# A change to a kernel

A Trainium2 kernel in raw Bass. Each change is traced through the code before it is run; then its result is given, and at the end why.

## The inputs

From the reference program:

~~~python
D_MODEL = 1024
BATCH = 1
SEQ = 512
DEPTH = 2
D_NSA = 512
D_LRU = 512
D_CONV = 512
D_MIX = D_NSA + D_LRU + D_CONV
HEAD_DIM = 64
N_HEADS = D_NSA // HEAD_DIM
N_KV = 2
N_REP = N_HEADS // N_KV
KV_W = N_KV * HEAD_DIM
L_CMP = 32
S_CMP = 16
CMP_HIDDEN = 256
L_SLC = 64
K_SEL = 16
WINDOW = 512
Q_BLOCK = 128
N_BRANCH = 3
ROPE_THETA = 10000.0
LRU_BLOCKS = 8
LRU_BLOCK_W = D_LRU // LRU_BLOCKS
LRU_CONV = 4
LRU_C = 8.0
CONV_K = 31
EPS = 1e-6
NEG = -1e30
FORCE = 1e4
COL_SIZES = (D_NSA, KV_W, KV_W, KV_W, KV_W, KV_W, KV_W, N_HEADS * N_BRANCH,
             D_NSA, D_LRU, D_LRU, D_CONV, D_CONV, D_CONV)
N_IN = D_NSA * 2 + KV_W * 6 + N_HEADS * N_BRANCH + D_LRU * 2 + D_CONV * 3
GRID_W = 64
MEM_LEN = 256
NEG_2 = -1e30
A_HEADS = 8
A_KV_HEADS = 2
B_HEADS = 8
B_KV_HEADS = 2
B_WINDOW = 128
C_HEADS = 8
C_Q_RANK = 256
C_KV_RANK = 128
C_NOPE = 64
C_ROPE = 32
C_V = 64
D_HEADS = 8
D_WIN_R = 8
D_WIN_C = 16
X_HEADS = 4
X_HEAD_DIM = 128
IN_AB = sum(AB_SIZES)
def setup_inputs(seed=0):
    out = dict(first_inputs(seed))
    for name, value in second_inputs(seed + 1).items():
        if name != "x":
            out[name + "_2"] = value
    return out
def setup_inputs(seed=0):
    import zlib
    import numpy as np
    out = dict(_drawn_inputs(seed))
    spreads = {}
    factors = {'norm_g': 3.485,
     'b_gate': 8.0,
     'cmp_pos': 8.0,
     'lru_b_a': 8.0,
     'lru_b_i': 8.0,
     'conv_dw_b': 3.587,
     'conv_ln_g': 6.511,
     'conv_ln_b': 7.163,
     'g_mix_2': 3.475,
     'g_qa_2': 8.0,
     'g_ka_2': 8.0,
     'sink_b_2': 64.0,
     'g_cq_2': 8.0,
     'g_ckv_2': 8.0,
     'rpb_d_2': 6.407,
     'g_xq_2': 7.287,
     'g_mem_2': 4.42}
    for name, (base, spread) in spreads.items():
        noise = np.random.default_rng([zlib.crc32(name.encode()), seed]).standard_normal(out[name].shape)
        drawn = base * np.exp(spread * noise) if base else spread * noise
        out[name] = __import__('jax').numpy.asarray(drawn.astype(out[name].dtype))
    for name, factor in factors.items():
        out[name] = (out[name] * factor).astype(out[name].dtype)
    return out
~~~

## The kernel

This version passes the check below. Parts that the changes do not touch are left out, as marked.

~~~python
from contextlib import ExitStack
import numpy as np
import concourse.bass as bass
from concourse import mybir
F32 = mybir.dt.float32
F32R = mybir.dt.float32r
I32 = mybir.dt.int32
ALU = mybir.AluOpType
ACT = mybir.ActivationFunctionType
AX = mybir.AxisListType
P = 128
T = 512
NT = T // P
# ... lines 14 to 16 left out
HD = 64
N_CMP = 31
CMP_PAD = 32
# ... lines 20 to 63 left out
    def __init__(self, part, kind, idx, weight, layer, col, chunks, operand, width=P, cols=T, twice=False, stat=None):
        self.part, self.kind, self.idx, self.weight, self.layer = part, kind, idx, weight, layer
# ... lines 66 to 69 left out
        if kind in HEAD_KINDS:
# ... lines 71 to 77 left out
def plan():
# ... lines 79 to 99 left out
    for l in range(LAYERS):
# ... lines 101 to 109 left out
        else:
# ... lines 111 to 118 left out
            for kind, i in LATENT_ORDER:
                query = kind in ("uq", "qc")
                add(("C", 0), kind, i, "w_uq_2" if query else "w_ukv_2", 0, 0, 2 if query else 1, ("cq",) if query else ("ckv",))
                first, wide, heads = {"uq": (HD, 96, 4), "qc": (0, 96, 2), "kc": (0, P, 2), "vc": (HD, P, 2)}[kind]
# ... lines 123 to 160 left out
PARAMS += [(("lru_lam", 0), 4), (("lru_lam", 1), 4), (("g_qa", 0), 1), (("g_ka", 0), 1), (("sink", 0), 8), (("g_cq", 0), 2), (("g_ckv", 0), 1),
           (("final_g", 0), 8), (("g_final", 0), 8)]
PARAM_AT = {}
_at = 0
for _name, _w in PARAMS:
# ... lines 166 to 172 stand in the diff
N_CONST = N_EXTRA = 0
for _name, _w in CONSTS:
    CONST_AT[_name] = (N_CONST, _w)
    N_CONST += _w
for _name, _w in EXTRA:
    EXTRA_AT[_name] = (N_EXTRA, _w)
    N_EXTRA += _w
def build(nc, stream, x_in, mem_in, pos_in, par_in, const_in, extra_in, lruw_in, bias_in, out, counts):
    STRIPS, PIECES, _ = plan()
    new = {}
    first_pass = counts is None
    with ExitStack() as ctx:
# ... lines 185 to 191 left out
        def mark(topic, key=None, by=1):
            seen = new.setdefault(topic, {})
            seen["#"] = seen.get("#", 0) + by
            assert key is None or key not in seen, (topic, key)
            if key is not None:
                seen[key] = seen["#"]
            return sem(topic), by
        def after(topic, key=None):
            if key is None:
                return sem(topic), new[topic]["#"]
            if first_pass:
                return sem(topic), 1
            return sem(topic), counts[topic][key]
# ... lines 205 to 218 left out
        sin_t = sb("sin_t", [P, T])
        ybuf = sb("ybuf", [P, 12, T])
        rstd = sb("rstd", [P, T])
        vz = sb("vz", [P, 4, NT, HD])
        vcz = sb("vcz", [P, NT, 2, HD])
        gates = sb("gates", [P, NT, 24])
# ... lines 225 to 233 left out
        def tmp(i, n=T):
            return temp[:, i * T:i * T + n]
# ... lines 236 to 239 left out
        def strip_bank(n):
            return bank[2 if n == 2 else 7 if n in LAST_GATE.values() else n % 2]
        bank = [ctx.enter_context(nc.psum_tensor(f"bank{i}", [P, T], F32)) for i in range(8)]
        def C(name):
            a, w = CONST_AT[name]
            return consts[:, a:a + w]
# ... lines 246 to 248 left out
        ident = C("ident")
# ... lines 250 to 296 left out
        def tiles(part):
# ... lines 298 to 301 left out
            if kind == "NSA":
                for j in range(4):
                    for i, br in [(None, 0)] + [(i, br) for i in range(NT) for br in (1, 2)]:
                        for r in range(2):
                            h = j + 4 * r
                            rows = slice(HD * r, HD * r + HD)
# ... lines 308 to 322 left out
            elif kind in ("A2", "B2", "C2", "D2"):
# ... lines 324 to 326 left out
                for j, i in order:
                        for r in range(2):
                            h = j + 4 * r if kind in ("A2", "B2") else 2 * j + r
                            qs = slice(P * i, P * i + P)
                            rows = slice(HD * r, HD * r + HD)
                            ks, mask, sink, scale, yc, more = slice(0, T), None, None, HD ** -0.5, j, None
                            if kind in ("A2", "B2"):
# ... lines 334 to 336 left out
                                if kind == "B2":
                                    lo, hi = max(0, i - 1), min(NT, i + 2)
                                    ks = slice(P * lo, P * hi)
# ... lines 340 to 343 left out
                            elif kind == "C2":
                                quarter = 32 * (2 * (j % 2) + r)
                                quarter = slice(quarter, quarter + 32)
                                q, v = [a[rows, qs] for a in latent("qc", j)], h
                                k = [a[rows, ks] for a in latent("kc", j)]
                                more = [a[quarter, qs] for a in latent("rope", j // 2)], [a[quarter, ks] for a in latent("rope", 2)]
                                scale = 96 ** -0.5
                            else:
                                q = qk(side_hi, side_lo, j, rows, qs)
                                v, kchunk, yc = h, 4 + j, 4 + j
                                mask = bias_t[:, h, 0 if i == 0 else 1, :]
                            if kind != "C2":
                                k = qk(side_hi, side_lo, kchunk, rows, ks)
                            nk = ks.stop - ks.start
                            pv = [vz_of(v)[:, ks.start // P + b, :] for b in range(nk // P)]
                            half, y, chunks = i % 2, ybuf[:, yc, P * (i - 1):P * (i + 1)], [yc]
                            if kind == "C2":
                                half, y, chunks = j % 2, ybuf[:, j - 1:j + 1, qs], [j - j % 2, j - j % 2 + 1]
                            size = 4
                            if kind == "D2":
                                size, half = 2, 0
                                q = [near_queries(a[rows, j, :], i) for a in (side_hi, side_lo)]
                                k = [near_keys(a[rows, kchunk, :], i) for a in (side_hi, side_lo)]
                                nk, pv, y = 2 * P, [vz_of(v)[:, b, :] for b in near_blocks(i)], near_out(ybuf[:, yc, :], i)
                            out.append(dict(q=q, k=k, more=more, nk=nk, mask=mask, scale=scale, sink=sink, gate=None, pv=pv, cmp=False, r=r,
                                            size=size, pos=2 * half + r, width=HD, y=y, near=i, chunks=chunks,
                                            qs=slice(P * half, P * half + P), start=True, stop=True))
            else:
                for pair in range(2):
                    for i in range(NT):
                        for r in range(2):
                            h = 2 * pair + r
                            qs = slice(P * i, P * i + P)
                            q = qk(side_hi, side_lo, h, slice(0, P), qs)
                            k = qk(side_hi, side_lo, 4 + pair, slice(0, P), slice(MEM * r, MEM * r + MEM))
                            out.append(dict(q=q, k=k, nk=MEM, mask=None, scale=P ** -0.5, sink=None, gate=None, cmp=False, r=r,
                                            pv=[vx[:, h, b, :] for b in range(MEM // P)], size=2, pos=r, width=P, start=True, stop=True,
                                            y=ybuf[:, 2 * pair:2 * pair + 2, qs], chunks=[2 * pair, 2 * pair + 1]))
# ... lines 382 to 387 left out
        vz2 = ybuf[:, 8:10, :].rearrange("p a b -> p (a b)").rearrange("p (v b d) -> p v b d", v=4, b=NT)
        vx = ybuf[:, 8:10, :].rearrange("p a b -> p (a b)").rearrange("p (h b d) -> p h b d", h=4, b=2)
        def extra(name):
            a = {"rotc": 0, "band": P, "colmask": P + 384}[name]
            return extra_sb[:, a:a + EXTRA_AT[name][1]]
        sq, sq_sum = [acc[:, 0, :], acc[:, 1, :]], acc[:, 2, :]
        mem_sq, mem_sq_sum = [tmp(0, MEM), tmp(1, MEM)], tmp(2, MEM)
        u_lru, xc, la2, li, la = tmp(0, T + 3), temp[:, T + 8:2 * T + 8], temp[:, 2 * T + 8:3 * T + 8], \
            temp[:, 3 * T + 8:4 * T + 8], temp[:, 4 * T + 8:5 * T + 8]
# ... lines 397 to 403 stand in the diff
        hid = temp[:, 8 * T:8 * T + 124].rearrange("p (c n) -> p c n", c=2)
        vcr = temp[:, 8 * T + 124:8 * T + 186]
        kcr = temp[:, 8 * T + 186:8 * T + 248]
        gsb = temp[0:24, 9 * T:10 * T]
        hs, hm, vcb = [tmp(6), tmp(7)], tmp(5), tmp(9)
        krb = ybuf[:, 10, :]
        E = [tmp(i) for i in range(E_RING)]
        PT = [tmp(E_RING), tmp(E_RING + 1), tmp(E_RING + 2), rstd[:, :]]
        gbuf = [tmp(0), tmp(1)]
        upb, actf = tmp(2), tmp(3)
        mstd = tmp(5, MEM)
        def col(i):
# ... lines 416 to 430 stand in the diff
                return [(extra("rotc"), "krope")]
            return []
        UNITS = []
        for s in sorted(STRIPS, key=lambda s: (s.n + 3, 1) if s.kind in ("qn", "kn") else (s.n + 1, 0)):
            s.units = []
            for u in rope_units(s):
                s.units.append(len(UNITS))
                UNITS.append(u)
        PROGRAM = [("tables",)]
        for l in range(LAYERS):
            PROGRAM += [("norm", ("h1", l), "norm_g", l), ("strips", ("A", l)), ("strips", ("B", l)), ("end",),
# ... lines 442 to 445 left out
        for l in range(LAYERS):
# ... lines 447 to 449 left out
            else:
                PROGRAM += [("norm", ("h2", l), "g_mix", l)]
                PROGRAM += [("strips", ("DN", 0)), ("end",), ("attend", ("D2", 0)),
                            ("strips", ("C", 0)), ("end",), ("mem", l), ("attend", ("C2", 0))]
# ... lines 454 to 466 left out
        for part, name in FACTOR.items():
# ... lines 468 to 477 left out
        for s in STRIPS:
            if s.stat is not None:
                SOURCE.setdefault(s.stat, {})[s.idx] = s.n
        def op_free(name, c):
            kind, l = name
            if name in (("h1", 1), ("h2", 0)):
                i = 0 if kind == "h1" else 1
                return STRIPS[part_range(STRIPS, ("OUT", i))[-1]].pieces[0] if c < 4 else last_of(part_range(STRIPS, ("PW", i))[-1])
            if name == ("h2", 1):
                return last_of(part_range(STRIPS, ("FF", 0, 1))[-1])
# ... lines 488 to 520 left out
        held, turned = {}, {}
# ... lines 522 to 530 left out
                    held[t["bank"]] = at_tile
# ... lines 532 to 569 left out
        def last_of(n):
            return STRIPS[min(n, len(STRIPS) - 1)].pieces[-1]
# ... lines 572 to 634 left out
        def RAW(n):
            return raws[n % 4] if STRIPS[n].part[0] == "AB" else raw[n % 2]
# ... lines 637 to 706 left out
        def _(sp):
            sp.dma_start(par[:, :], par_in).then_inc(*mark("par_in", 0, 16))
            def load(p):
                q = PIECES[p]
                at, m, w = q.at, q.m, q.w
                if p >= RAW_RING:
                    last = p - RAW_RING
                    sp.wait_ge(*after("weights_used" if PIECES[last].whole else split_topic(last), last))
# ... lines 715 to 723 left out
            sp.dma_start(ybuf[:, 1, :].bitcast(I32), pos_in.partition_broadcast(P)).then_inc(*mark("pos_in", 0, 16))
            def swap_rows(n):
                u = STRIPS[n].units[0]
                sp.wait_ge(*after("head_normed" if STRIPS[n].kind in ("qn", "kn") else "strip_taken", n))
                if UNITS[u - 2][0] is None:
                    sp.wait_ge(*after("roped", u - 2))
                for a in range(0, P, 32):
                    b = a + 32 if a % HD == 0 else a - 32
                    sp.dma_start(swapped[u % 2][a:a + 32, :], RAW(n)[b:b + 32, :]
                                 ).then_inc(*mark(f"swapped{u % 2}", u if a == 96 else None, 16))
            swaps = {}
            rng = part_range(STRIPS, ("AB", 0))
            for u in range(len(UNITS)):
                for s in STRIPS[rng[0]:rng[-1] + 1]:
                    if u in s.units:
                        m = s.n + 2 if s.kind in ("qn", "kn") else s.n
                        swaps.setdefault(min(last_of(m) + 10, last_of(rng[-1]) + 8), []).append(s.n)
# ... lines 741 to 744 left out
            for c in range(DC):
                sp.wait_ge(*after("y_out", c))
                sp.dma_start(out[P * c:P * c + P, :], ybuf[:, c, :]).then_inc(*mark("stored", c, 16))
            sp.wait_ge(*after("stored"))
        @block.tensor
        def _(pe):
# ... lines 751 to 754 left out
            def warm(dst, count):
                for _ in range(count):
                    pe.matmul(bank[dst][:, :], ident, C("causal"), start=True, stop=True)
            def factor_sum(name):
# ... lines 759 to 762 left out
                for i in range(nt):
                    ins = pe.matmul(bank[7][:, at + i:at + i + 1], total[:, P * i:P * i + P], C("ones")[:, 0:1], start=True, stop=True)
# ... lines 765 to 767 left out
            def factor_spread(name):
                _, _, nt, _, _, r, _ = sums_of(name)
                pe.wait_ge(*after("factor", name))
                for i in range(nt):
                    ins = pe.matmul(bank[7][:, P * i:P * i + P], r[:, i:i + 1].to_broadcast([P, P]), ident, start=True, stop=True)
                ins.then_inc(*mark("factor_spread", name))
            def first_spread():
                _, _, nt, _, _, r, _ = sums_of(("first", 0))
                pe.wait_ge(*after("factor", ("first", 0)))
                for i in range(nt):
                    ins = pe.matmul(bank[5][:, P * i:P * i + P], r[:, i:i + 1].to_broadcast([P, P]), ident, start=True, stop=True)
                ins.then_inc(*mark("first_spread", 0))
            def strip(n, fresh, between, held=None):
                s = STRIPS[n]
                if held is not None:
# ... lines 783 to 788 stand in the diff
                    if s.whole:
                        pe.wait_ge(*after(f"weights_in{p % RAW_RING}", p))
                    else:
                        pe.wait_ge(*after(split_topic(p), p))
                    for k in range(k0, k0 + m):
                        if k in between:
                            between[k]()
                        if fresh and s.operand[0] == "cmp":
# ... lines 797 to 801 left out
                        cols = slice((k - k0) * w, (k - k0) * w + w)
# ... lines 803 to 807 left out
                        if k == k0 + m - 1:
                            ins.then_inc(*mark("weights_used", p))
                        yield k
            def side(n):
# ... lines 812 to 815 left out
                if s.n in TURNS:
                    src, _ = turn_src(s)
# ... lines 818 to 822 left out
                    for b in range(s.cols // P):
                        dst = bank[4 + s.turn % 2]
                        ins = pe.transpose(dst[:, P * b:P * b + P], src[:, P * b:P * b + P], ident)
                    ins.then_inc(*mark("v_turned", s.turn))
                if s.kind == "cmp2" and s.idx == 1:
                    pe.wait_ge(*after("strip_taken", n))
                    for g in range(2):
                        ins = pe.transpose(bank[6][0:N_CMP, HD * g:HD * g + HD], vcr[0:HD, N_CMP * g:N_CMP * g + N_CMP], ident[0:HD, 0:HD])
                    ins.then_inc(*mark("vc_turned", s.layer[0]))
                if s.kind == "g":
                    l = s.layer
                    pe.wait_ge(*after("gates_sig", l))
                    for i in range(NT):
                        ins = pe.transpose(bank[6][:, 24 * i:24 * i + 24], gsb[:, P * i:P * i + P], ident[0:24, 0:24])
                    ins.then_inc(*mark("gates_turned", l))
            def rotate(n):
# ... lines 839 to 845 stand in the diff
                        pe.wait_ge(*after("rope_taken", u - 1))
                    pe.matmul(bank[3][:, :], rot, rope_src(s), start=True, stop=True).then_inc(*mark("rotated", u))
            def head_sum(n):
                s = STRIPS[n]
                w = head_sums(n)[0]
                ones = C("halves")[:, 0:P:HD] if w == 2 else C("ones")[:, 0:1]
# ... lines 852 to 856 left out
                for i in range(NT):
                    for p in parts:
                        ins = pe.matmul(bank[2][:, w * i:w * i + w], hs[p % 2][:, P * i:P * i + P], ones, start=(p == parts[0]), stop=(p == n))
                ins.then_inc(*mark("head_sum", n))
            def late(n):
# ... lines 862 to 877 left out
                for i in range(NT):
                    for e in range(w):
                        f = r[:, w * i + e:w * i + e + 1].to_broadcast([P, P // w])
                        ins = pe.matmul(bank[6][P // w * e:P // w * e + P // w, P * i:P * i + P], f, ident, start=True, stop=True)
# ... lines 882 to 891 left out
            def attend(part):
                ts, between = ATT[part], extras(part)
                steps = DRAIN[part[0]]
                def free_banks(tiles_of):
                    for t in tiles_of:
                        if t["held"] is not None:
# ... lines 898 to 1057 left out
        def _(act):
            state = {"split": 0}
            def split_to(p_end):
                while state["split"] <= min(p_end, len(PIECES) - 1):
# ... lines 1062 to 1067 left out
                    if BEFORE_IN_SLOT[p] is not None:
                        act.wait_ge(*after("weights_used", BEFORE_IN_SLOT[p]))
                    act.activation(w_hi[:, j, 0:m * w], w_raw[:, p % RAW_RING, 0:m * w], ACT.Copy
                                   ).then_inc(*mark("weights_high", p))
            def high(name, k, src, scale=1.0):
                act.activation(operand(name, k)[0], src, ACT.Copy, scale=scale).then_inc(*mark("operand_high", (name, k)))
            def square(name, c, src):
# ... lines 1075 to 1077 left out
                act.activation(total if c == 0 else buf[c % 2], src, ACT.Square).then_inc(*mark("squares", (name, c)))
            def norm(name, g, l, last):
# ... lines 1080 to 1091 left out
                if name not in SOURCE:
                    split_to(last_of(first_strip(name) + 1))
                    for c in range(DC):
                        square(name, c, x_t[:, c, :])
            def high_of(name, c):
                if op_free(name, c) is not None:
                    act.wait_ge(*after("weights_used", op_free(name, c)))
# ... lines 1099 to 1109 left out
            def factor_copy(name):
                _, _, nt, _, _, _, _ = sums_of(name)
                act.wait_ge(*after("factor_spread", name))
                act.activation(mstd if name[0] == "mem" else rstd[:, :], bank[7][:, 0:P * nt], ACT.Copy).then_inc(*mark("factor_in", name))
            def evac(n):
                s = STRIPS[n]
                k = s.kind
                if k in ("z_lru", "z_conv", "z_nsa"):
                    c = s.idx + {"z_nsa": 0, "z_lru": 4, "z_conv": 8}[k]
                    act.wait_ge(*after("strip_taken", n))
                    act.activation(ybuf[:, c, :], ybuf[:, c, :], ACT.Silu).then_inc(*mark("z_silu", n))
                elif k == "glu_b":
                    act.wait_ge(*after("strip_taken", n))
                    act.activation(gb, gb, ACT.Sigmoid).then_inc(*mark("glu_sig", n))
# ... lines 1124 to 1129 stand in the diff
                        act.wait_ge(*after("head_sum", n - 1 if k == "ckv" else n - 2))
                    act.activation(hs[n % 2], HN(n), ACT.Square).then_inc(*mark("head_squares", n))
                elif k == "cmp1":
                    kv, c = s.idx
                    act.wait_ge(*after("strip_taken", n))
                    act.activation(hid[:, c, :], hid[:, c, :], ACT.Silu).then_inc(*mark("cmp_silu", (s.layer, c)))
# ... lines 1136 to 1138 left out
                elif k == "resid" and s.stat is not None:
                    act.wait_ge(*after("strip_taken", n))
                    if s.stat == ("h2", 0):
# ... lines 1142 to 1144 left out
                        act.activation(x, x, ACT.Copy, scale=PR("final_g", 0, s.idx)).then_inc(*mark("x_gained", s.idx))
# ... lines 1146 to 1154 left out
                elif k == "cmp2" and s.idx == 0:
                    act.wait_ge(*after("strip_taken", n))
                    act.activation(kc_hi[:, :, 0:N_CMP], kcr.rearrange("p (g n) -> p g n", g=2), ACT.Copy
                                   ).then_inc(*mark("kc_high", s.layer[0]))
                elif k in ("qd", "kd", "xq", "xk"):
                    act.wait_ge(*after("strip_taken", n))
                    hi, _ = direct(s)
                    act.activation(hi, raw[n % 2][:, 0:s.cols], ACT.Copy).then_inc(*mark("direct_high", n))
                elif k == "uq":
                    act.wait_ge(*after("weights_used", last_of(n)))
                    act.activation(RAW(n), bank[n % 2][:, :], ACT.Copy).then_inc(*mark("latent_raw", n))
                elif k == "vc":
                    act.wait_ge(*after("weights_used", last_of(n)))
                    act.activation(turn_src(s)[0], bank[n % 2][:, :], ACT.Copy).then_inc(*mark("latent_raw", n))
                elif k in ("qc", "kc"):
                    act.wait_ge(*after("weights_used", last_of(n)))
                    act.activation(latent(k, s.idx)[0], bank[n % 2][:, :], ACT.Copy).then_inc(*mark("direct_high", n))
# ... lines 1172 to 1177 left out
            def side(n):
# ... lines 1179 to 1183 left out
                if s.kind not in ("qn", "kn", "uq"):
                    roped(n)
            def roped(n):
                s = STRIPS[n]
                for u in s.units:
                    dst = UNITS[u][1]
                    if isinstance(dst, int):
                        act.wait_ge(*after("roped", u))
                        act.activation(side_hi[:, dst, :], rr, ACT.Copy).then_inc(*mark("roped_high", u))
                    elif dst[0] == "latent":
                        act.wait_ge(*after("roped", u))
                        act.activation(latent("rope", s.idx)[0], rr2[s.idx], ACT.Copy).then_inc(*mark("roped_high", u))
# ... lines 1196 to 1203 left out
            def late(n):
# ... lines 1205 to 1211 left out
                if s.kind == "u_lru":
# ... lines 1213 to 1220 left out
                    act.activation(la2, gate_r, ACT.Exp, scale=sp16n[:, k:k + 1]).then_inc(*mark("lru_a", (l, c)))
                    act.wait_ge(*after("lru_a", (l, c)))
                    act.activation(gate_r, gate_r, ACT.Tanh, scale=sp8[:, k:k + 1]).then_inc(*mark("lru_th", (l, c)))
            def attend(part):
                ts, between = ATT[part], extras(part)
                def exps(t):
                    a = t["a"]
                    if t["cmp"]:
                        if t["r"] == 1:
                            act.wait_ge(*after("cmp_shifted", a))
                            e = pair_rows(t | {"a": a - 1})
                            act.activation(e, e, ACT.Exp, scale=t["scale"]).then_inc(*mark("exps", a))
# ... lines 1233 to 1237 left out
                    act.activation(e, e, ACT.Exp, bias=m, scale=-1.0, accum_out=total).then_inc(*mark("exps", a))
                    if t["sink"] is not None:
                        act.activation(sinks, t["sink"], ACT.Exp, bias=m).then_inc(*mark("sinks", a))
                def copy(t):
# ... lines 1242 to 1246 left out
                    act.activation(PT[a % PT_RING][:, 0:n], bank[t["turn"]][:, 0:n], ACT.Copy).then_inc(*mark("probs_copied", a))
# ... lines 1248 to 1300 left out
            def sines():
                act.wait_ge(*after("angles", 0))
                act.activation(sin_t[:, :], ybuf[:, 2, :], ACT.Sin).then_inc(*mark("sines", 0))
                act.activation(cos_t[:, :], ybuf[:, 3, :], ACT.Sin).then_inc(*mark("sines", 1))
# ... lines 1305 to 1309 left out
            for at, step in enumerate(PROGRAM):
                kind = step[0]
                if kind == "tables":
                    act.wait_ge(*after("lam_abs", 0))
                    act.activation(small[:, 8:16], small[:, 0:8], ACT.Exp, scale=-1.0).then_inc(*mark("lam_exp", 0))
# ... lines 1315 to 1368 left out
        def _(dve):
            state = {"split": 0}
            def settle(ins):
                ins.then_inc(*mark("dve_step"))
                dve.wait_ge(*after("dve_step"))
# ... lines 1374 to 1455 left out
            def evac(n):
# ... lines 1457 to 1460 left out
                dve.wait_ge(*after("weights_used", last_of(n)))
                src = strip_bank(n)
                if k in ("z_lru", "z_conv", "z_nsa"):
                    c = s.idx + {"z_nsa": 0, "z_lru": 4, "z_conv": 8}[k]
                    scaled(n, ybuf[:, c, :]).then_inc(*mark("strip_taken", n))
# ... lines 1466 to 1487 left out
                elif k in ("q", "k_s", "k_w", "k_c", "qr", "kr", "krope"):
                    scaled(n, RAW(n)).then_inc(*mark("strip_taken", n))
                elif k == "uq":
                    dve.wait_ge(*after("latent_raw", n))
                    dve.tensor_tensor(rr2[s.idx], src[:, :], cos_t[:, :], ALU.mult).then_inc(*mark("strip_taken", n))
# ... lines 1493 to 1500 left out
                elif k == "cmp1":
                    dve.tensor_copy(hid[:, s.idx[1], :], src[:, 0:62]).then_inc(*mark("strip_taken", n))
                elif k == "cmp2":
                    l = s.layer[0]
                    if s.idx == 0:
                        dve.tensor_copy(kcr, src[:, 0:62]).then_inc(*mark("strip_taken", n))
# ... lines 1507 to 1513 left out
                    else:
                        dve.tensor_copy(vcr, src[:, 0:62]).then_inc(*mark("strip_taken", n))
                elif k == "pw2":
                    c = 8 + s.idx
                    dve.tensor_tensor(ybuf[:, c, :], src[:, :], ybuf[:, c, :], ALU.mult).then_inc(*mark("strip_taken", n))
                elif k == "resid":
                    dve.tensor_tensor(x_t[:, s.idx, :], src[:, :], x_t[:, s.idx, :], ALU.add).then_inc(*mark("strip_taken", n))
# ... lines 1521 to 1534 left out
                elif k in ("qc", "kc"):
                    hi, lo = latent(k, s.idx)
                    dve.wait_ge(*after("direct_high", n))
                    dve.tensor_tensor(lo, src[:, :], hi.bitcast(F32), ALU.subtract).then_inc(*mark("strip_taken", n))
# ... lines 1539 to 1549 left out
            def head_factor(n):
                w, size, v, r, t = head_sums(n)
                dve.wait_ge(*after("head_sum", n))
                dve.tensor_scalar(v, bank[2][:, 0:NT * w], 1.0 / size, EPS, ALU.mult, ALU.add).then_inc(*mark("head_mean", n))
# ... lines 1554 to 1575 left out
            def side(n):
# ... lines 1577 to 1589 left out
                if s.kind == "resid" and s.stat is not None:
# ... lines 1591 to 1596 left out
                if n in TURNS:
                    i, heads = s.turn, turn_src(s)[1]
                    dve.wait_ge(*after("v_turned", i))
                    src = bank[4 + i % 2]
                    if heads is None:
                        ins = dve.tensor_copy(vx[:, s.idx, :, :].rearrange("p a b -> p (a b)"), src[:, 0:MEM])
                    else:
                        src = src[:, :].rearrange("p (b d) -> p b d", b=NT)
                        for r, v in enumerate(heads):
                            ins = dve.tensor_copy(vz_of(v), src[:, :, HD * r:HD * r + HD])
# ... lines 1607 to 1610 left out
                if s.kind == "cmp2" and s.idx == 1:
                    dve.wait_ge(*after("vc_turned", s.layer[0]))
                    for b in range(NT):
                        ins = dve.tensor_copy(vcz[CMP_PAD * b:CMP_PAD * b + N_CMP, b, :, :], bank[6][0:N_CMP, 0:P].rearrange("p (g d) -> p g d", g=2))
                    settle(ins)
                if s.kind == "g":
                    l = s.layer
                    dve.wait_ge(*after("gates_turned", l))
                    settle(dve.tensor_copy(gates[:, :, :].rearrange("p i g -> p (i g)"), bank[6][:, 0:NT * 24]))
                    g0 = gates[:, 0, :].rearrange("p (h b) -> p h b", b=3)[:, :, 0]
                    dve.tensor_scalar(g0, g0, C("cmp_any"), None, ALU.mult)
            def scale_bias(h):
                b = bias_t[:, h, :, :].rearrange("p e (a r c) -> p (e a) r c", a=2, r=GRID_ROWS)
                m = extra("colmask").rearrange("p (a c) -> p a c", a=4)
                for a in range(4):
                    ins = dve.scalar_tensor_tensor(out=b[:, a], in0=b[:, a], scalar=float(HD) ** 0.5, in1=m[:, a].unsqueeze(1).to_broadcast([P, GRID_ROWS, SPAN]),
                                                   op0=ALU.mult, op1=ALU.add)
                settle(ins)
            def rope(n):
# ... lines 1630 to 1640 stand in the diff
                            dve.wait_ge(*after("extra_in", "colmask"))
                    to = rr2[s.idx] if s.kind == "uq" else rr if dst != "krope" else krb
                    ins = dve.tensor_tensor(rt[:, :], turned[:, :], sin[:, :], ALU.mult)
                    if s.kind == "uq":
                        ins.then_inc(*mark("rope_taken", u))
                    else:
                        settle(ins)
                        dve.tensor_tensor(to[:, :], src[:, :], cos[:, :], ALU.mult).then_inc(*mark("rope_taken", u))
                    dve.wait_ge(*after("rope_taken", u))
                    dve.tensor_tensor(to[:, :], to[:, :], rt[:, :], ALU.add).then_inc(*mark("roped", u))
                    dve.wait_ge(*after("roped", u))
                    if isinstance(dst, int):
                        dve.wait_ge(*after("roped_high", u))
                        settle(dve.tensor_tensor(side_lo[:, dst, :], rr, side_hi[:, dst, :].bitcast(F32), ALU.subtract))
                    elif dst == "cmp":
                        cmp_blocks(s.layer, 0)
            def later(n):
                s = STRIPS[n]
                if s.kind == "uq":
                    hi, lo = latent("rope", s.idx)
                    dve.wait_ge(*after("roped_high", s.units[0]))
# ... lines 1662 to 1670 left out
            def last(n):
                s = STRIPS[n]
                if s.kind == "u_lru":
# ... lines 1674 to 1678 left out
                    dve.tensor_tensor(ybuf[:, 4 + c, :], gate_i, ybuf[:, 4 + c, :], ALU.mult).then_inc(*mark("lru_out", (l, c)))
# ... lines 1680 to 1684 left out
            def cmp_blocks(l, kv):
                if kv == 1:
                    dve.wait_ge(*after("weights_used", last_of(cmp_strip(l, 0, 1))))
                pos = PR("cmp_pos", l, 32 * kv, 32).rearrange("p (a k) -> p a k", a=2)
                dst = cmpf[:, 0:992].rearrange("p (k g n) -> p k g n", k=16, g=2)
                for g in range(2):
                    for odd in range(2):
                        rows = slice(HD * g, HD * g + HD)
                        src = (rr, vcb)[kv][rows, :].rearrange("p (n k a) -> p k a n", k=8, a=2)
                        for part in range(2):
                            ks = slice(8 * part, 8 * part + 8)
                            ins = dve.tensor_tensor(dst[HD * odd:HD * odd + HD, ks, g, :], src[:, :, odd, part:part + N_CMP],
                                                    pos[rows, odd, ks].unsqueeze(2).to_broadcast([HD, 8, N_CMP]), ALU.add)
                ins.then_inc(*mark("cmp_blocks", (l, kv)))
            def attend(part):
                ts, between = ATT[part], extras(part)
                def maxed(t):
# ... lines 1702 to 1706 left out
                    if t["cmp"]:
                        dve.tensor_tensor(e, x, t["mask"], ALU.add).then_inc(*mark("maxed", a))
                        if t["r"] == 1:
                            dve.wait_ge(*after("maxed", a))
                            first = t | {"a": a - 1}
                            rows, tops = pair_rows(first), pair_sums(first)[1].rearrange("p (r b) -> p r b", r=2)
                            dve.tensor_reduce(tops, rows, AX.X, ALU.max).then_inc(*mark("cmp_topped", a))
# ... lines 1714 to 1717 left out
                        ins = dve.tensor_scalar(e, x, -t["scale"], None, ALU.mult, ALU.min, accum_out=MX(a))
# ... lines 1719 to 1723 left out
                def normed(pair):
# ... lines 1725 to 1731 left out
                    if t["cmp"]:
                        rows, parts = pair_rows(t), total.rearrange("p (r b) -> p r b", r=2)
# ... lines 1734 to 1815 left out
            def extra_stage(kind, l, c=None):
                if kind == "split":
                    low(l, c, mixed(l, c))
                elif kind == "ln_mean":
                    dve.wait_ge(*after("ln_sum", l))
                    dve.tensor_scalar(LN_MEAN, bank[7][:, 0:NT], 1.0 / 512, None, ALU.mult).then_inc(*mark("ln_mean", l))
# ... lines 1822 to 1824 left out
                elif kind == "ln_factor":
                    dve.wait_ge(*after("ln_var", l))
                    dve.tensor_scalar(LN_V, bank[7][:, 0:NT], 1.0 / 512, EPS, ALU.mult, ALU.add).then_inc(*mark("ln_mean_square", l))
# ... lines 1828 to 1868 left out
                settle(dve.tensor_scalar(ang, ang, C("inv_freq"), None, ALU.mult))
# ... lines 1870 to 1954 left out
        def _(pool):
            def settle(ins):
                ins.then_inc(*mark("pool_step"))
                pool.wait_ge(*after("pool_step"))
# ... lines 1959 to 1985 left out
            def attend(part):
                groups, l = groups_of(part), part[1]
                def shifted(pair):
                    a = pair[1]["a"]
                    pool.wait_ge(*after("cmp_topped", a))
                    rows, tops = pair_rows(pair[0]), pair_sums(pair[0])[1].rearrange("p (r b) -> p r b", r=2)
                    pool.tensor_tensor(rows, rows, tops.unsqueeze(3).to_broadcast([P, 2, NT, CMP_PAD]), ALU.subtract).then_inc(*mark("cmp_shifted", a))
                def scaled(pair):
# ... lines 1994 to 1996 left out
                    if t["cmp"]:
                        rows, parts = pair_rows(t), total.rearrange("p (r b) -> p r b", r=2)
# ... lines 1999 to 2001 left out
                    for r, t in enumerate(pair):
                        e = E[t["a"] % E_RING][:, 0:t["nk"]]
                        if t["gate"] is not None:
                            ins = pool.tensor_scalar(e, e, total[:, r:r + 1], t["gate"], ALU.mult, ALU.mult)
                        else:
                            ins = pool.tensor_scalar(e, e, total[:, r:r + 1], C("ones")[:, 0:1], ALU.mult, ALU.mult)
# ... lines 2008 to 2010 left out
                for s in range(steps_of(part)):
                    now, behind = in_group(groups, s), in_group(groups, s - 1)
                    for p in range(2):
                        for pair in behind[p:p + 1]:
                            scaled(pair)
                        for pair in now[p:p + 1]:
                            if pair[0]["cmp"]:
                                shifted(pair)
                    ahead = last_of(FOLLOWS[part] + 1)
# ... lines 2020 to 2029 left out
            def rope_keys():
                krope = next(s for s in STRIPS if s.kind == "krope")
                pool.wait_ge(*after("roped", krope.units[0]))
# ... lines 2033 to 2046 left out
            split_to(last_of(2))
            decay()
            for step in PROGRAM:
                if step[0] == "attend":
                    if step[1][0] != "X2":
                        split_to(last_of(FOLLOWS[step[1]] - 1))
                        if step[1][0] == "C2":
                            rope_keys()
                        attend(step[1])
            split_to(len(PIECES) - 1)
    return new
def shape_constants():
# ... lines 2059 to 2073 stand in the diff
        inv_freq=(f(10000.0) ** (-(2 * (d % 32)).astype(f) / f(HD))).astype(f)[:, None],
    )
    pos = np.arange(T)
    inv64 = (f(10000.0) ** (-np.arange(0, 64, 2, dtype=f) / f(64))).astype(f)
    inv32 = (f(10000.0) ** (-np.arange(0, 32, 2, dtype=f) / f(32))).astype(f)
    a1 = pos.astype(f)[None, :] * inv64[d % 32][:, None]
# ... lines 2080 to 2082 left out
    rotc = np.zeros((P, P), f)
# ... lines 2084 to 2091 left out
    extra = dict(rotc=rotc, band=np.where(np.abs(xb - P - q) <= 128, 0, NEG).astype(f),
                 cos2d=np.cos(a2).astype(f), sin2d=(swap_sign * np.sin(a2)).astype(f), cos1d=np.cos(a1).astype(f), sin1d=(swap_sign * np.sin(a1)).astype(f),
                 cosc=np.cos(ac).astype(f), sinc=np.sin(ac).astype(f),
                 colmask=np.concatenate(near, 1).astype(f))
    return (np.concatenate([named[k] for k, _ in CONSTS], 1), np.concatenate([extra[k] for k, _ in EXTRA], 1))
def pack_weights(a):
    strips, pieces, size = plan()
    heads = np.concatenate([HD * (j + 4 * r) + np.arange(HD) for j in range(4) for r in range(2)])
# ... lines 2100 to 2118 left out
def pack_params(a):
    def cols(v):
        return v.reshape(-1, P).T
    out = np.zeros((P, N_PARAM), np.float32)
# ... lines 2123 to 2125 left out
    for l in range(LAYERS):
        for name, src in (("norm_g", "norm_g"), ("lru_conv_b", "lru_conv_b"), ("lru_b_a", "lru_b_a"), ("lru_b_i", "lru_b_i"),
                          ("dw_b", "conv_dw_b"), ("ln_g", "conv_ln_g"), ("ln_b", "conv_ln_b"), ("g_mix", "g_mix_2"),
                          ("g_xq", "g_xq_2"), ("g_mem", "g_mem_2"), ("g_ffn", "g_ffn_2"), ("lru_lam", "lru_lam")):
            put(name, l, cols(a[src][l]))
# ... lines 2131 to 2187 left out
~~~

## The check

Each version is built for the chip and then run in the instruction-level simulator with its race detector on. The run must end, and the outputs must be finite and agree with the reference within bounds. A version can fail by a data race, a semaphore race, a deadlock, NaN or inf, wrong values, a read of memory that it has not written, or a refusal by the build. The simulator fills memory that was never written with NaN and refuses most reads of bytes that still belong to an earlier tile.

## Change 1, to the kernel above

~~~diff
--- before.py
+++ after.py
@@ -166,7 +166,7 @@
     PARAM_AT[_name] = (_at, _w)
     _at += _w
 N_PARAM = _at
-CONSTS = [("ident", P), ("ones", P), ("halves", P), ("rot", P), ("causal", T), ("cmp_mask", NT * CMP_PAD), ("cmp_any", 1), ("inv_freq", 1)]
+CONSTS = [("ident", P), ("ones", P), ("halves", P), ("causal", T), ("cmp_mask", NT * CMP_PAD), ("cmp_any", 1), ("inv_freq", 1)]
 EXTRA = [("rotc", P), ("band", 384), ("cos2d", T), ("sin2d", T), ("cos1d", T), ("sin1d", T), ("cosc", T), ("sinc", T),
          ("colmask", GRID)]
 CONST_AT, EXTRA_AT = {}, {}
@@ -397,7 +397,7 @@
         xrun, gate_r, gate_i, gb = bank[3][:, :], bank[4][:, :], bank[5][:, :], bank[6][:, :]
         lruw = temp[:, 6 * T + 8:6 * T + 8 + 8 * P].rearrange("p (c m) -> p c m", c=8)
         raws, raw = [tmp(0), tmp(1), tmp(5), tmp(8)], [tmp(0), tmp(1)]
-        swapped = [tmp(2), tmp(10)]
+        swapped, sin_r = [tmp(2), tmp(10)], ybuf[:, 3, :]
         rt, rr, rr2 = tmp(2), tmp(3), [tmp(3), tmp(4)]
         vraw = [tmp(4), tmp(5)]
         cmpf = temp[:, 6 * T:6 * T + 1024]
@@ -416,15 +416,15 @@
             return small[:, i:i + 1]
         def rope_units(s):
             if s.kind in ("q", "qn"):
-                return [(C("rot") if s.kind == "q" else None, s.idx)]
+                return [("rows" if s.kind == "q" else None, s.idx)]
             if s.kind in ("k_s", "kn"):
-                return [(C("rot") if s.kind == "k_s" else None, 4)]
+                return [("rows" if s.kind == "k_s" else None, 4)]
             if s.kind in ("qr", "kr"):
                 return [(None, 5 + s.idx if s.kind == "qr" else 9)]
             if s.kind == "k_w":
-                return [(C("rot"), 5)]
+                return [("rows", 5)]
             if s.kind == "k_c":
-                return [(C("rot"), "cmp")]
+                return [("rows", "cmp")]
             if s.kind == "uq":
                 return [(extra("rotc"), ("latent", s.idx))]
             if s.kind == "krope":
@@ -783,6 +783,9 @@
                     pe.wait_ge(*after("maxed", held))
                 if n > 2:
                     pe.wait_ge(*taken(n - 1 if n in LAST_GATE.values() else n - 2))
+                    held_by = STRIPS[n - 2]
+                    if held_by.units and held_by.part[0] == "B":
+                        pe.wait_ge(*after("rows_swapped", held_by.units[0]))
                 dst = strip_bank(n)[0:s.out, 0:s.cols]
                 for p in s.pieces:
                     k0, m, w = PIECES[p].k, PIECES[p].m, PIECES[p].w
@@ -839,7 +842,7 @@
                 s = STRIPS[n]
                 for u in s.units:
                     rot, _ = UNITS[u]
-                    if rot is None:
+                    if rot is None or s.part[0] == "B":
                         continue
                     pe.wait_ge(*after("latent_raw" if s.kind == "uq" else "strip_taken", n))
                     if u >= 1:
@@ -1124,6 +1127,15 @@
                 elif k == "g":
                     act.wait_ge(*after("strip_taken", n))
                     act.activation(gsb, gsb, ACT.Sigmoid, bias=PR("b_gate", s.layer)[0:24, :]).then_inc(*mark("gates_sig", s.layer))
+                elif k in ("q", "k_s", "k_w", "k_c"):
+                    u = s.units[0]
+                    act.wait_ge(*after("weights_used", last_of(n)))
+                    if u >= 2 and UNITS[u - 2][0] == "rows":
+                        act.wait_ge(*after("roped", u - 2))
+                    for a in range(0, P, HD):
+                        act.activation(swapped[u % 2][a:a + 32, :], strip_bank(n)[a + 32:a + HD, :], ACT.Copy, scale=-1.0)
+                        ins = act.activation(swapped[u % 2][a + 32:a + HD, :], strip_bank(n)[a:a + 32, :], ACT.Copy)
+                    ins.then_inc(*mark("rows_swapped", u))
                 elif k in ("qn", "kn", "cq", "ckv"):
                     act.wait_ge(*after("strip_taken", n))
                     if k == "ckv" or k == "qn" and s.idx >= 1:
@@ -1630,11 +1642,15 @@
                 s = STRIPS[n]
                 for u in s.units:
                     dst = UNITS[u][1]
-                    src, swap = RAW(n), UNITS[u][0] is None
-                    dve.wait_ge(*after(f"swapped{u % 2}" if swap else "rotated", u))
+                    by_rows = s.part[0] == "B"
+                    src, swap = RAW(n), UNITS[u][0] is None or by_rows
+                    if by_rows and s.kind == "k_c":
+                        settle(dve.tensor_tensor(sin_r, sin_t[:, :], rstd[:, :], ALU.mult))
+                    dve.wait_ge(*after("rows_swapped" if by_rows else f"swapped{u % 2}" if swap else "rotated", u))
                     turned, rt = (swapped[u % 2], swapped[u % 2]) if swap else (bank[3], tmp(2))
                     table = {"qn": "2d", "kn": "2d", "qr": "1d", "kr": "1d", "krope": "c"}.get(s.kind)
                     cos, sin = tables_of(s)
+                    sin = sin_r if by_rows else sin
                     if table is not None:
                         dve.wait_ge(*after("tables_in_" + table, "sin"))
                         if table == "2d":
@@ -2059,15 +2075,11 @@
     f = np.float32
     d = np.arange(P)
     swap_sign = np.where(d % HD < 32, -1, 1).astype(f)[:, None]
-    rot = np.zeros((P, P), f)
-    for o in range(P):
-        rot[o + 32 if o % HD < 32 else o - 32, o] = -1 if o % HD < 32 else 1
     q, x = d[:, None], np.arange(T)[None, :]
     n = np.arange(CMP_PAD)[None, None, :]
     t = (P * np.arange(NT))[None, :, None] + d[:, None, None]
     named = dict(
         ident=np.eye(P, dtype=f), ones=np.ones((P, P), f), halves=(d[:, None] // HD == d[None, :] // HD).astype(f),
-        rot=rot,
         causal=np.where(x - 384 <= q, 0, NEG).astype(f),
         cmp_mask=np.where((n < N_CMP) & (S_CMP * n + L_CMP - 1 <= t), 0, NEG).astype(f).reshape(P, -1),
         cmp_any=(d[:, None] >= L_CMP - 1).astype(f),
~~~

### Trace

1. The diff, hunk by hunk.
- CONSTS loses `("rot", P)`; `consts` narrows by 128 columns, and later names shift through CONST_AT.
- `sin_r = ybuf[:, 3, :]` is a new name.
- `rope_units` puts the string "rows" where `C("rot")` stood, for q, k_s, k_w and k_c.
- PE `strip` gains a wait on `rows_swapped` of strip n-2's unit, when that strip is in part B and has units.
- PE `rotate` skips part B, so there is no matmul into bank 3 and no `rotated` mark there.
- ACT `evac` gains four copies per strip from `strip_bank(n)` into `swapped[u % 2]` (tmp(2) or tmp(10)), then marks `rows_swapped`.
- DVE `rope` forms `sin_r` at k_c, waits on `rows_swapped`, and uses `swapped` with `sin_r`.
- `shape_constants` drops `rot`.

2. Does a reader of `rot` remain? The constants are packed by `[named[k] for k, _ in CONSTS]`, so both sides lose the entry together. The four `C("rot")` uses are replaced. The only printed matmul taking a rot operand is in `rotate`, and `s.part[0] == "B"` skips it. A string reaches no matmul if all four kinds sit in part B. The plan lines placing them are left out, but the attention program and the new code agree on it.

3. Is the arithmetic the same? The old matrix had `-1` at row o+32 for o % 64 < 32, and +1 at o-32 otherwise. The copies for a=0 write rows 0-31 from 32-63 with `scale=-1.0` and rows 32-63 from 0-31; a=64 does likewise. The sign and row map agree. The old source was RAW, which `scaled(n, RAW(n))` wrote; the copies take unscaled PSUM. The missing column factor enters through `sin_r = sin_t * rstd`. Row swapping commutes with a factor per column, so the product is equal.

4. Are the ACT operands legal? Each spans 32 partitions starting at 0, 32, 64 or 96, reading fp32 PSUM and writing SBUF. The Trainium skill allows ScalarE to read PSUM. Input and output start in different quadrants, and the Trainium skill's held and hang model concerns VectorE; DVE here gets `turned` and `sin` both from partition 0. The shapes are 32 by 512 on both sides.

5. Do the swap buffers recycle safely between ropes? Unit 0 uses tmp(2), unit 1 tmp(10), unit 2 tmp(2) again. ACT waits `roped` of u-2, and that mark sits on the final add, the last reader of `rt`. For seven units per layer (4 q, k_s, k_w, k_c), layer 1 begins at u=7, whose u-2 is 5, again "rows". `rt` is `swapped[u % 2]`, so DVE overwrites its own turned input in place; `settle(ins)` follows before the add. That pair is covered.

6. Can ACT's new wait deadlock? UNITS is sorted with `s.n + 1` for these kinds, which fits rope(n) running one step after evac(n). ACT at evac(n) needs `roped` of the unit two back, marked before DVE waits `roped_high` for that unit. The unit before that needs ACT's `roped()`, one step earlier. PE's strip n+1 wants `rows_swapped` of n-1, whose inputs are already on the way. No cycle shows in the printed lines; the driving loops are left out.

7. Does PE overwrite a bank before ACT has read it? Strip n+2 has the same parity as n and waits both `taken(n)` and `rows_swapped` of strip n. A gate strip in bank 7 does not touch that bank. The PE write against the ACT read is ordered.

8. Now DVE against ACT on that bank. DVE's evac for these kinds runs `dve.wait_ge(*after("weights_used", last_of(n)))`, then `scaled(n, RAW(n))` from `src = strip_bank(n)`. ACT runs `act.wait_ge(*after("weights_used", last_of(n)))`, then four reads of `strip_bank(n)`. Both are released by the same increment. Is one ordered behind the other? ACT does not wait `strip_taken`, and the DVE side is unchanged and cannot name `rows_swapped`, a new topic whose only DVE wait is in `rope`, after the evacuation. ACT's other wait, `roped` of u-2, concerns an older strip. So both read one bank at once: for an even strip, bank 0, all four quadrants by DVE, and one quadrant per ACT copy.

9. Is a read beside a read a conflict? The Trainium skill's PSUM page says two engines on the same bank × quadrant at once raise `PSUM_COLLISION`, reads against reads included, with mostly wrong data returned; it asks for semaphores by bank × quadrant. The kernel's own handling points the same way: for uq, ACT copies `bank[n % 2]` to RAW, and DVE then waits `latent_raw` before `rr2 = src * cos_t`, although that product reads the bank and not RAW. For qc and kc, DVE waits `direct_high`. Elsewhere in `evac`, ACT waits `strip_taken` first. The new branch is the one without either wait. The fault stands for every such strip on the chip; whether the simulator reports read-read overlap is not shown.

10. Other users of tmp(2): `la2` is `temp[:, 2 * T + 8:3 * T + 8]`, overlapping tmp(2) in all but its first 8 columns. The old code wrote tmp(2) from DVE in its own sequence. Now ACT writes it early, with no wait for u = 0 or 1 beyond `weights_used`. PE's wait on the strip two back bounds DVE's progress loosely. Which strips separate u_lru from the first B rope is left out, so this stays open and unranked as a certain fault.

11. `ybuf[:, 3, :]`: its first use is as the source of the cosine Sin. A second user is z_nsa with idx 3, `c = 3`, evacuated by DVE and gated by Silu in place. If z_nsa comes before k_c, its data would be lost; if it comes after the last rope, nothing is lost. The plan lines deciding this are left out. That k_c precedes the other ropes is implied by `sin_r` being formed only there; this order too is unseen.

12. Weighing: the arithmetic, slot recycling and PE ordering close. The unordered ACT and DVE accesses to one PSUM bank are present at the first B strip on every schedule. The forecast is a data race, reported as a PSUM bank conflict; the main doubt is how the detector treats two reads.

Verdict before the run: it fails with a data race (chance of passing: 27 in 100).

### Result

The version failed with a data race.

~~~text
PsumBankConflict: PSUM bank conflict (core 0): DVE READ(bank0) and the earlier Activation READ(bank0) both use PSUM bank 0, partitions 0-31, and nothing orders them: the earlier instruction is Activation instruction #106 and engine DVE is only synchronized with Activation instructions through #102.
Prior Instruction I-15185 : ACT Activation out=[dt.float32@temp_set+181248:[[5632, 32], [1, 512]]] in=[dt.float32@bank0_set:[[512, 32], [1, 512]], 0, 1, 0] func=ActivationFunctionType.Copy 
Current Instruction I-19588 : DVE TensorTensor wait:S[s_weights_used]>=42 out=[dt.float32@temp_set:[[5632, 128], [1, 512]]] in=[dt.float32@bank0_set:[[512, 128], [1, 512]], dt.float32@rstd_set:[[512, 128], [1, 512]]] op=AluOpType.mult  update:S[s_strip_taken]++1
~~~

## Trying a fix

Steps 8 and 9 found this fault. The message's Activation #106 is one of the new `evac` copies, reading `bank0` and writing tmp(2); the DVE TensorTensor is `scaled` reading `bank0`, released only by `weights_used` >= 42. One repair is to order the two readers of each q, k_s, k_w and k_c strip.

~~~diff
--- before.py
+++ after.py
@@ -1130,5 +1130,5 @@
                 elif k in ("q", "k_s", "k_w", "k_c"):
                     u = s.units[0]
-                    act.wait_ge(*after("weights_used", last_of(n)))
+                    act.wait_ge(*after("strip_taken", n))
                     if u >= 2 and UNITS[u - 2][0] == "rows":
                         act.wait_ge(*after("roped", u - 2))
~~~

`strip_taken` is marked by the DVE read that follows `weights_used`, so all four ACT copies now come after both the matmuls and that read. `rows_swapped` still holds PE off the bank. DVE takes the strip before its rope waits for the copies, so a cycle is unlikely, as with the other branches that wait for `strip_taken`. The remaining risk is a hidden fault in `ybuf[:, 3, :]` or in `la2` over tmp(2). Chance of passing: 71 in 100.

The patched version passed the check.

The run confirms that the order cures the read-read conflict in the simulator; the patched version was not run on a chip. The wait keeps ACT's copies from overlapping DVE's evacuation of the same strip, and the row copies and `sin_r` stay. The opposite order, DVE's evacuation waiting for `rows_swapped`, would also separate the readers. The pass also shows no fault in the forecast's two doubts, `ybuf[:, 3, :]` and `la2`.

## Why change 1 failed

The Trainium skill's PSUM page gives the rule: two engines need an order on one bank × quadrant, two reads included. Before the change DVE's evacuation stood alone, since PE rotated RAW from SBUF after `strip_taken`.

The fault could show on a chip too if the two reads overlap in time: the same page reports ScalarE-read against VectorE-read raising PSUM_COLLISION on 20/20 executes, and colliding readers mostly getting wrong data. This kernel was not run on one.

The trace in hindsight. The forecast was right. Step 8 decided it, and step 9 supplied the read-read rule. One sentence of step 9 is false: that ACT waits `strip_taken` first elsewhere in `evac` does not hold for vc, where ACT waits `weights_used` and copies `bank[n % 2]`. DVE's vc lines are left out, so it is not shown that the new branch is the only one without either wait. The forecast does not rest on this. The result settles step 9's doubt: the simulator does report two reads. That the pair belongs to the first B strip, as step 12 says, is likely but not shown, since the message names no strip.

Step 2 (kinds in part B), step 5 (layer order), step 6 (driving loops), step 8 (the body of `scaled`) and steps 10 and 11 rested partly on left-out lines; the message confirms step 8. The patched version keeps the early write of `tmp(2)`, now behind `strip_taken`, and the use of `ybuf[:, 3, :]` for `sin_r`. It passed, so step 11's feared loss of data did not show, and step 10's overlap gave no race under the added wait. Whether step 10's overlap was ordered in the failing version stays unsettled. The pass also bears out step 6: even with the added wait on DVE there was no deadlock.

To carry over. When a change lets a second engine access a PSUM bank in a 32-partition quadrant that another engine also accesses, check that one access is ordered after the other's completion; a shared wait on the matmul that filled the bank does not order the two, and even two reads collide if they overlap in time.
